# A change to a kernel

A Trainium2 kernel in raw Bass. Each change is traced through the code before it is run; then its result is given, and at the end why.

## The inputs

From the reference program:

~~~python
D_MODEL = 1024
BATCH = 1
SEQ = 1024
DEPTH = 1
DEC_BATCH = 8
DEC_SEQ = 8
PAST_LEN = 1024
PAGE_SIZE = 128
D_MIX = D_MODEL
HEAD_DIM = 64
H_GLA = (3 * D_MIX) // (8 * HEAD_DIM)
GLA_DK = HEAD_DIM // 2
GLA_DV = HEAD_DIM
GLA_LR = 16
GLA_GATE_NORM = 16.0
GLA_CHUNK = 64
GLA_W = H_GLA * GLA_DV
POOL_WIDTH = D_MIX // 4
POOL_WINDOWS = (2, 4, 8, 16)
POOL_GROUP = POOL_WIDTH // 4
POOL_HIST = 16 - 1
H_FOX = (3 * D_MIX) // (8 * HEAD_DIM)
FOX_W = H_FOX * HEAD_DIM
Q_BLOCK = 128
N_META = 16
EPS = 1e-6
SPLIT_SIZES = (H_GLA * GLA_DK, H_GLA * GLA_DK, GLA_W, GLA_LR, GLA_W,
               POOL_WIDTH, POOL_WIDTH,
               FOX_W, FOX_W, FOX_W, H_FOX, FOX_W)
D_IN = sum(SPLIT_SIZES)
SPLIT_IDX = tuple(sum(SPLIT_SIZES[:i + 1]) for i in range(len(SPLIT_SIZES) - 1))
kernel_name = "hymba_gla_pool_fox_step"
_drawn_inputs = setup_inputs
def setup_inputs(seed: int = 0) -> dict:
    key = jax.random.key(seed)
    ks = jax.random.split(key, 24)
    n_pages = PAST_LEN // PAGE_SIZE
    n_used = DEC_BATCH * n_pages
    n_phys = (n_used * 5) // 4
    nrm = jax.random.normal
    page_table = jax.random.permutation(ks[0], n_phys)[:n_used].reshape(DEC_BATCH, n_pages).astype(jnp.int32)
    fox_bias_base = jnp.linspace(1.0, 4.0, H_FOX)[None, :]
    return {
        "x_prompt": nrm(ks[1], (BATCH, SEQ, D_MODEL), jnp.float32),
        "x_sample": nrm(ks[2], (DEC_BATCH, DEC_SEQ, D_MODEL), jnp.float32),
        "cache_fox_k": nrm(ks[3], (DEPTH, n_phys, PAGE_SIZE, H_FOX, HEAD_DIM), jnp.float32),
        "cache_fox_v": nrm(ks[4], (DEPTH, n_phys, PAGE_SIZE, H_FOX, HEAD_DIM), jnp.float32),
        "cache_fox_logf": jax.nn.log_sigmoid(2.0 + 0.5 * nrm(ks[5], (DEPTH, n_phys, PAGE_SIZE, H_FOX), jnp.float32)),
        "state_gla": 0.5 * nrm(ks[6], (DEPTH, DEC_BATCH, H_GLA, GLA_DK, GLA_DV), jnp.float32),
        "state_pool": nrm(ks[7], (DEPTH, DEC_BATCH, POOL_HIST, POOL_WIDTH), jnp.float32),
        "page_table": page_table,
        "meta_tokens": nrm(ks[8], (N_META, D_MODEL), jnp.float32),
        "norm_pre": 1.0 + 0.05 * nrm(ks[9], (DEPTH, D_MODEL), jnp.float32),
        "norm_post": 1.0 + 0.05 * nrm(ks[10], (DEPTH, D_MODEL), jnp.float32),
        "w_in": nrm(ks[11], (DEPTH, D_MODEL, D_IN), jnp.float32) * D_MODEL ** -0.5,
        "gla_w_up": nrm(ks[12], (DEPTH, GLA_LR, H_GLA * GLA_DK), jnp.float32) * GLA_LR ** -0.5,
        "gla_b_gate": 0.1 * nrm(ks[13], (DEPTH, H_GLA * GLA_DK), jnp.float32),
        "gla_norm": 1.0 + 0.05 * nrm(ks[14], (DEPTH, GLA_DV), jnp.float32),
        "pool_w": nrm(ks[15], (DEPTH, 4, POOL_GROUP, POOL_GROUP), jnp.float32) * POOL_GROUP ** -0.5,
        "pool_scale": 1.0 + 0.1 * nrm(ks[16], (DEPTH, POOL_WIDTH), jnp.float32),
        "fox_b_f": fox_bias_base + 0.3 * nrm(ks[17], (DEPTH, H_FOX), jnp.float32),
        "w_out": nrm(ks[18], (DEPTH, D_MIX, D_MODEL), jnp.float32) * D_MIX ** -0.5,
    }
def setup_inputs(seed=0):
    import zlib
    import numpy as np
    out = dict(_drawn_inputs(seed))
    spreads = {}
    factors = {'cache_fox_logf': 3.956}
    for name, (base, spread) in spreads.items():
        noise = np.random.default_rng([zlib.crc32(name.encode()), seed]).standard_normal(out[name].shape)
        drawn = base * np.exp(spread * noise) if base else spread * noise
        out[name] = __import__('jax').numpy.asarray(drawn.astype(out[name].dtype))
    for name, factor in factors.items():
        out[name] = (out[name] * factor).astype(out[name].dtype)
    return out
~~~

## The kernel

This version passes the check below. Parts that the changes do not touch are left out, as marked.

~~~python
from contextlib import ExitStack
import concourse.bass as bass
from concourse import mybir
F32 = mybir.dt.float32
F32R = mybir.dt.float32r
BF16 = mybir.dt.bfloat16
I32 = mybir.dt.int32
ALU = mybir.AluOpType
ACT = mybir.ActivationFunctionType
AX = mybir.AxisListType
P = 128
D = 1024
# ... lines 13 to 17 left out
NT = LP + NS
TH = NT // 3
NTILE = SEQ // P
H, HD = 6, 64
DK, DV = 32, 64
LR = 16
PAGE, NPAGE = 128, 8
PAST = PAGE * NPAGE
HIST = 15
CH = 64
NCH = SEQ // CH
EPS = 1e-6
GATE = 1.0 / 16.0
NEG = -1e30
SLOT = 384
W_GQ, W_GK, W_GV, W_LR, W_GG = 0, 192, 384, 768, 784
W_PV, W_PG, W_FQ, W_FK, W_FV, W_FF, W_FG = 1168, 1424, 1680, 2064, 2448, 2832, 2838
CHUNKS = [[(W_LR, 0, LR), (W_FF, LR, H)]]
CHUNKS += [[(W_GV + P * i, 0, P)] for i in range(3)]
CHUNKS += [[(W_PV + P * i, 0, P)] for i in range(2)]
CHUNKS += [[(W_GK, 0, P)], [(W_GQ, 0, P)], [(W_GQ + P, 0, 64), (W_GK + P, 64, 64)]]
CHUNKS += [[(W_FK + P * i, 0, P)] for i in range(3)]
CHUNKS += [[(W_FQ + P * i, 0, P)] for i in range(2)]
CHUNKS += [[(W_FV + P * i, 0, P)] for i in range(3)]
CHUNKS += [[(W_GG + P * i, 0, P)] for i in range(3)]
CHUNKS += [[(W_PG + P * i, 0, P)] for i in range(2)]
CHUNKS += [[(W_FG + P * i, 0, P)] for i in range(3)]
CHUNKS += [[(W_FQ + 2 * P, 0, P)]]
C_LF, C_GV, C_PV, C_GKA, C_GQA, C_QKB = 0, 1, 4, 6, 7, 8
C_FK, C_FV, C_GG, C_PG, C_FG = 9, 14, 17, 20, 22
NCHUNK = len(CHUNKS)
C_FQ = [12, 13, NCHUNK - 1]
GATES = list(range(C_GG, C_FG + 3))
GBLOCKS = [(NMETA + P * j, P) for j in range(NTILE)] + [(LP, NS), (0, NMETA)]
PIECES = [(NMETA, SLOT), (NMETA + SLOT, SLOT), (NMETA + 2 * SLOT, NT - NMETA - 2 * SLOT)]
def side_jobs():
    s = {c: [] for c in range(NCHUNK)}
    s[1] = [("gate", g, t) for g in range(2) for t in range(3)]
    s[6] = []
    s[4] = [("v_rows", b) for b in range(10)] + [("hist",), ("pool_last", 0), ("logf_rows",), ("page_prefix",)]
    s[5] = [("pool_last", 1)] + [("pool", 0, i) for i in range(3)]
    s[6] += [("pool", 1, i) for i in range(3)]
    s[8] = [("kd_rows", i) for i in range(5)] + [("state", 0)]
    gla = [("sample_q",)]
    for j in range(NTILE):
        if j:
            gla += [("out", j - 1)]
        gla += [("scores", j), ("state", 2 * j + 1), ("state", 2 * j + 2)]
    gla += [("sample_scores",), ("out", 7), ("sample_out",), ("sample_state", 0), ("sample_state", 1)]
    for c in range(4):
        s[9 + c] = gla[(0, 10, 20, 28)[c]:(10, 20, 28, len(gla))[c]]
    s[13] = [("meansq", i, q) for i in range(3) for q in range(3)]
    s[14] = [("k_rows", t) for t in range(9)]
    s[16] = [("fv_rows", t) for t in range(10)]
    return s
# ... lines 73 to 79 stand in the diff
def p1_chunks(j):
    m = NMETA + P * (j + 1)
    n = -(-m // 512)
    edges = [(m * i // n + 15) // 16 * 16 for i in range(n)] + [m]
    return list(zip(edges[:-1], edges[1:]))
QUARTER = 256
QUARTERS = [(p, q) for p in range(3) for q in range(4)]
P1_UNITS = [(j, c) for j in range(NTILE) for c in range(len(p1_chunks(j)))]
def score_width(j):
    return NMETA + P * (j + 1)
def turn_units(p, q):
    return [(p, q, s) for s in range(q + 2)]
SAMPLE_THIRDS = [(0, 344), (344, 688), (688, 1024)]
def sample_keys(b):
    return [("R", ("page_kT", b, i, p)) for i in range(2) for p in range(3)]
def sample_turns(b):
    return [("R", ("s_probsT", b, 0)), ("R", ("s_probsT", b, 1))]
def sample_products(b):
    items = [("R", ("s_attend", b - 1))] if b else []
    items += [("L", (b + 1, i)) for i in range(3)] if 1 <= b < NB - 1 else []
    return items + ([("R", ("s_scores", b, i)) for i in range(3)] if b < NB else [])
def plan():
    order = []
    def scored(p, q):
        return [(p, j, c) for j, c in P1_UNITS if j // 2 == q]
    def score(p, j, c):
        if c + 1 < len(p1_chunks(j)):
            return [("S", ("P1", p, j, c))], []
        return [("S", ("P1", p, j, c)), ("N", (p, j))], [("M", (p, j))]
    late = []
    for u in scored(0, 0):
        items, exps = score(*u)
        order += items
        late += exps
    order += late + sample_keys(0)[:3]
    late = []
    for u in scored(0, 1):
        items, exps = score(*u)
        order += items
        late += exps
    order += sample_keys(0)[3:]
    behind = []
    for n_q, (p, q) in enumerate(QUARTERS):
        if n_q:
            order += late
            late = []
        if 2 <= n_q <= NB + 2:
            order += sample_products(n_q - 2)
        if behind:
            order += [("V", unit) for unit in behind] + [("R", ("sum",) + behind[0][:2])]
# ... lines 130 to 138 left out
        after = 2 if q == 3 else 0
# ... lines 140 to 190 left out
def build(nc, a, o):
    with ExitStack() as ctx:
        def sb(name, shape, dt=F32):
            return ctx.enter_context(nc.sbuf_tensor(name, shape, dt))
        def sem(name):
            return ctx.enter_context(nc.semaphore(name))
        def stage(*tensors):
            with ExitStack() as s:
                return [s.enter_context(nc.sbuf_tensor(n, d, t)) for n, d, t in tensors]
        _, wol_a = stage(("pad_y", [P, 8 * NT], F32), ("wol_a", [P, 6, D], F32R))
# ... lines 201 to 205 left out
        ident = sb("ident", [P, P])
# ... lines 207 to 242 left out
        PS = ctx.enter_context(nc.psum_tensor("PS", [P, 8, 512], F32))
# ... lines 244 to 247 left out
        _, kpage, pagesB, kT, sprob, q_diag, sprobT0, rows_even, nf_b, PT, rows_odd = stage(
# ... lines 249 to 253 left out
        _, yh0, yl0, yh1, yl1, xres, zout, woh, wol_b, gpost = stage(
# ... lines 255 to 258 left out
        _, wuh, wul, _, low_h, low_l = stage(
            ("pad_c", [P, 2 * NT], F32), ("wuh", [P, GW], F32R), ("wul", [P, GW], F32R),
            ("pad_d", [P, 2 * NT - 2 * GW], F32), ("low_h", [P, NT], F32R), ("low_l", [P, NT], F32R))
        wo_raw_a, _, wo_raw_b = stage(("wo_raw_a", [P, 6, D], F32), ("pad_b", [P, 6 * NT + 8 * D], F32),
# ... lines 263 to 299 left out
        rstd, refine = RA[:, 4 * D:4 * D + 9], RA[:, 4 * D + 9:4 * D + 18]
# ... lines 301 to 320 left out
        sq_done, sqv_done, rms_done, xs_done = sem("sq_done"), sem("sqv_done"), sem("rms_done"), sem("xs_done")
        wg_half, whi_half = sem("wg_half"), sem("whi_half")
        refined, xs_pool, gpre_full, gpre_done = sem("refined"), sem("xs_pool"), sem("gpre_full"), sem("gpre_done")
# ... lines 324 to 364 left out
        def bank(key):
            return PS[:, place(key)[0], :]
# ... lines 367 to 378 left out
        def drained(eng, key):
            _, free, before = place(key)
# ... lines 381 to 383 left out
        def chunk_psum(c):
            return PS[:, 3 * (c % 2):3 * (c % 2) + 3, 0:TH]
# ... lines 386 to 389 left out
        def s_slot(user):
            n = slot_of(user)
            return PS[:, 2 * n:2 * n + 2, :].rearrange("p b t -> p (b t)")
        def s_head(user, i):
            return PS[:, 2 * slot_of(user) + i, :]
# ... lines 395 to 397 left out
        def s_taken(pe, user):
# ... lines 399 to 401 left out
            if last[0] == "P1":
                pe.wait_ge(p1_done, P1S.index(last) + 1)
# ... lines 404 to 444 left out
        def o_quarter():
            return PS[:, 4, 0:QUARTER]
# ... lines 447 to 449 left out
        XORDER = [NTILE] + list(range(NTILE))
        def x_halves(i):
            t = XORDER[i]
            for half in range(2):
                ks = slice(4 * half, 4 * half + 4)
                src = PS[:, (6, 1)[i % 2] + half, :].rearrange("p (k t) -> p k t", t=P)
# ... lines 456 to 459 left out
        def x_scaled(eng, i):
            if i in SCALED_POOL:
                eng.wait_ge(xs_pool, SCALED_POOL.index(i) + 1)
            else:
                eng.wait_ge(xs_done, SCALED_DVE.index(i) + 1)
# ... lines 465 to 475 left out
        def first_out(t):
            n_, col = ((3, 0), (4, 0), (4, 2 * P), (5, 0))[t]
            return PS[:, n_, col:col + FIRST_COLS[t].stop - FIRST_COLS[t].start]
        def low_out(t, rows=64):
            return PS[0:rows, (0, 5, 0, 1)[t], 0:FIRST_COLS[t].stop - FIRST_COLS[t].start]
# ... lines 481 to 494 left out
        def _(sp):
# ... lines 496 to 510 left out
            for i, t in enumerate(XORDER):
# ... lines 512 to 635 left out
                    s_ready(sp, ("T", 2, 2, 3))
                elif k == 7:
                    sp.wait_ge(p1_done, len(P1S))
                sp.dma_start(wo_raw[k], wo_src[k]).then_inc(d_wo[k], 16)
            sp.dma_start(gpost[:, :], a["norm_post"][0:1, :].to_broadcast([P, D])).then_inc(d_post, 16)
            for n, t in enumerate(PROJ):
                m = P if t < NTILE else NS
                rows = slice(P * t, P * t + P)
                x, y = ((a["x_prompt"][0, rows], o["y_p"][0, rows]) if t < NTILE else
                        (a["x_sample"].rearrange("b t n -> (b t) n"), o["y_s"].rearrange("b t n -> (b t) n")))
                if n:
                    sp.wait_ge(y_done, 2 * n)
                sp.dma_start(xres[0:m, :], x).then_inc(d_xres, 16)
                for half in range(2):
                    cols = slice(D // 2 * half, D // 2 * half + D // 2)
                    sp.wait_ge(y_done, 2 * n + half + 1)
                    sp.dma_start(y[:, cols], zout[0:m, cols]).then_inc(d_y, 16)
            sp.wait_ge(d_y, 32 * len(PROJ))
            sp.wait_ge(d_k_out, 16 * 10)
            sp.wait_ge(d_state_out, 16 * NB)
            sp.wait_ge(d_pool_out, 16 * (NB + 1))
            sp.wait_ge(d_out, 16 * (3 + 1 + 2 + 10))
        @block.gpsimd
        def _(pool):
            g = pool
            n = [0]
            def link(ins):
                n[0] += 1
                ins.then_inc(pool_step, 1)
                g.wait_ge(pool_step, n[0])
            link(g.memset(wr[:, 0, :, LR + H:32], 0.0))
            g.memset(eps[:, :], EPS).then_inc(wz, 1)
            g.memset(w_up, 0.0).then_inc(wup_zero, 1)
            def keep(ap, pattern, base, mult, fill=0.0, op=ALU.is_ge, last=False):
                ins = g.affine_select(out=ap, in_=ap, compare_op=op, fill=fill, base=base, pattern=pattern,
                                      channel_multiplier=mult)
                if last:
                    ins.then_inc(consts_set, 1)
                else:
                    link(ins)
            g.dma_start(pidx[:, :], a["page_table"].rearrange("b (g a) -> (b g) a", a=1)).then_inc(d_idx, 16)
            g.dma_start(ptab[:, :], a["page_table"].rearrange("(a b) g -> a (b g)", a=1)).then_inc(d_ptab, 16)
            link(g.memset(one[:, :], 1.0))
            for m in (ident, identb):
                link(g.memset(m[:, :], 0.0))
                keep(m[:, :], [[-1, P]], 0, 1, 1.0, ALU.not_equal, last=m is identb)
            g.wait_ge(d_idx, 16)
            g.indirect_dma_start(QK[0:NS, 3, 0:PAGE * H], None,
                                 a["cache_fox_logf"][0].rearrange("g p h -> g (p h)"),
                                 bass.IndirectOffsetOnAxis(ap=pidx[:, 0:1], axis=0)).then_inc(d_lf, 16)
            w_scale(g, 1)
# ... lines 687 to 693 stand in the diff
            link(g.memset(E[64:P, 5, :], 0.0))
            for i in range(4):
                r = slice(64 * (i % 2), 64 * (i % 2) + 64)
                g.dma_start(pool_w[r, i // 2, r], a["pool_w"][0, i]).then_inc(d_poolw, 16)
            g.wait_ge(xt_full, 2 * 9)
            w_low(g, 2)
            link(g.memset(reset, 1.0))
            link(g.memset(reset[:, 0:1], 0.0))
            link(g.memset(reset[:, NMETA:LP].rearrange("p (c t) -> p c t", t=CH)[:, :, 0:1], 0.0))
            link(g.memset(reset[:, LP:NT].rearrange("p (c t) -> p c t", t=TS)[:, :, 0:1], 0.0))
            g.memset(ones_row, 1.0).then_inc(consts_set, 1)
            link(g.memset(page_before[:, :], 1.0))
            pb = page_before[:, :].rearrange("p (b g) -> p b g", g=NPAGE)
            keep(pb, [[-NPAGE, NB], [0, NPAGE]], 0, 1)
            keep(pb, [[NPAGE, NB], [1, NPAGE]], -1, -1)
            link(g.memset(head_of[:, :], 1.0))
            keep(head_of[:, :], [[-DK, 4]], 0, 1)
            keep(head_of[:, :], [[DK, 4]], DK - 1, -1)
            link(g.memset(causal[:, :], 1.0))
            keep(causal[:, :], [[1, CH]], CH, -1)
            keep(causal[0:CH, :], [[1, CH]], 0, -1, last=True)
            link(g.memset(causal_s[:, :], 1.0))
            cs = causal_s[:, :].rearrange("p (b t) -> p b t", t=TS)
            keep(cs, [[TS, NB], [1, TS]], 0, -1)
            keep(cs, [[-TS, NB], [0, TS]], 0, 1)
            link(g.memset(same_seq[:, :], 1.0))
            keep(same_seq[:, :], [[-TS, NB]], 0, 1)
            keep(same_seq[:, :], [[TS, NB]], TS - 1, -1)
            link(g.memset(block_mean[:, :], 0.0))
            for r in (slice(0, 64), slice(64, P)):
                link(g.memset(block_mean[r, r], 1.0 / DV))
            g.memset(pmax[:, :, :, :], -3e38).then_inc(pmax_low, 1)
            link(g.memset(mask_neg[:, :], 0.0))
            keep(mask_neg[:, :], [[-1, P]], 0, 1, NEG)
            link(g.memset(mask_new[:, :], 0.0))
            keep(mask_new[:, :], [[-1, TS]], 0, 1, NEG)
            link(g.memset(pick_q[:, :], 0.0))
            pq = pick_q[:, :].rearrange("p (h i q) -> p h i q", i=4, q=TS)[:, :, 0:2, :]
            keep(pq, [[0, 3], [0, 2], [1, TS]], 0, -1, 1.0, ALU.not_equal, last=True)
            v_cache = a["cache_fox_v"][0].rearrange("g p h d -> g p (h d)")
            def load_values(b, i):
                u = b % 2
                if b >= 2 and i == 0:
                    drained(g, ("s_attend", b - 2))
                for page in range(3 * i, min(3 * i + 3, NPAGE)):
                    g.dma_start(v_pages[u][:, page, :], cache_page(g, v_cache, NPAGE * b + page)).then_inc(d_v[u], 16)
                if i == 2:
                    new = VR[TS * b:TS * b + TS, NTILE, :]
                    g.dma_start(v_new[:, u, :], new).then_inc(d_v[u], 16)
            for c in range(3, NCHUNK):
                w_low(g, c)
# ... lines 745 to 773 left out
        def _(act):
            n = [0]
            def link(ins):
                n[0] += 1
                ins.then_inc(act_step, 1)
                act.wait_ge(act_step, n[0])
            def x_squares(i):
                t = XORDER[i]
                act.wait_ge(d_x[t], 16 if t < NTILE else 32)
                m = n_of(t)
                if i:
                    act.wait_ge(sq_done, SQUARED_ACT.index(i))
                act.activation(squares[0:m, :], xrows[0:m, t, :], ACT.Square,
                               accum_out=ssq[0:m, t:t + 1]).then_inc(sq_done, 1)
            def x_roots(i, n_):
                t = XORDER[i]
                m = n_of(t)
                if n_ == 2 and i + 1 in SQUARED_DVE:
                    act.wait_ge(sq_done, SQUARED_ACT.index(i) + 1)
                    act.wait_ge(sqv_done, SQUARED_DVE.index(i + 1) + 1)
                else:
                    act.wait_ge(sq_done, SQUARED_ACT.index(i + n_ - 1) + 1)
                act.activation(refine[0:m, t:t + n_], ssq[0:m, t:t + n_], ACT.Identity, bias=eps[0:m, :], scale=1.0 / D)
                act.activation(rstd[0:m, t:t + n_], ssq[0:m, t:t + n_], ACT.Sqrt, bias=eps[0:m, :], scale=1.0 / D
                               ).then_inc(rms_done, 1)
# ... lines 799 to 857 left out
            def drain(key):
                kind = key[0]
                if kind == "gate":
                    _, g, t = key
# ... lines 862 to 882 left out
                elif kind == "pool":
                    _, i, q = key
# ... lines 885 to 911 left out
                elif kind == "meansq":
                    _, i, q = key
# ... lines 914 to 924 left out
            def store(c):
# ... lines 926 to 943 left out
                elif c in C_FQ:
# ... lines 945 to 947 left out
                    act.activation(thirds(QK[:, 3 + C_FQ.index(c), :]), src, ACT.Copy, scale=HD ** -0.5).then_inc(done, 1)
                elif c in GATES:
                    act.wait_ge(in_full, c + 1)
                    act.wait_ge(o_normed, 3)
                    if GATES.index(c) >= 2:
                        act.wait_ge(gated, GATES.index(c) - 1)
                    act.activation(thirds(gtmp[GATES.index(c) % 2]), src, ACT.Exp, scale=-1.0).then_inc(gexp_done, 1)
# ... lines 955 to 1003 left out
            def exps(p, j):
                act.wait_ge(nm_done, EI[p, j] + 1)
                if p:
                    act.wait_ge(inv_done, QUARTERS.index((p - 1, j // 2)) + 1)
# ... lines 1008 to 1010 left out
            def squares_out(user):
                t = user[1]
                n_ = PROJ.index(t)
# ... lines 1014 to 1032 left out
                elif k == 6:
                    s_ready(act, ("T", 2, 2, 3))
                act.wait_ge(d_wo[k], 16)
                act.activation(woh[:, k, :], wo_raw[k], ACT.Copy).then_inc(wohi_done, 1)
            def y_high(n_):
                t = PROJ[1 + n_]
                drained(act, ("sum", 2, t // 2))
                if n_ >= 2:
                    s_ready(act, ("proj", PROJ[n_ - 1]))
                act.activation(yh[n_ % 2][:, :, :], Y[:, :, ycol(t):ycol(t) + P], ACT.Copy).then_inc(yhi_done, 1)
            for kind, key in PLAN:
                if kind == "Y":
                    y_high(PROJ.index(key[1]) - 1)
                elif kind == "W":
                    wo_high(key)
                elif kind == "E":
                    squares_out(key)
                elif kind == "M":
                    exps(*key)
                elif kind == "S" and key[0] == "T" and by_act(key[1:]):
                    src, dst = turn_ready(act, key[1:])
                    act.activation(dst, src, ACT.Copy).then_inc(pt_act, 1)
                elif kind != "R":
                    continue
                elif key[0] == "page_kT":
                    _, b, i, p = key
                    src = ring_ready(act, key)
                    act.activation(kT[:, p, 512 * i:512 * i + 512], src, ACT.Copy).then_inc(freed(key), 1)
                elif key[0] == "s_scores" and key[2] == 2:
                    b = key[1]
                    act.wait_ge(smax_done, b + 1)
                    act.activation(sprob[:, b % 2, :], sprob[:, b % 2, :], ACT.Exp, bias=nmax[0:96, b % 2:b % 2 + 1],
                                   accum_out=rsum[0:96, b % 2:b % 2 + 1]).then_inc(sexp_done, 1)
                elif key[0] == "s_probsT":
                    _, b, part = key
                    u = b % 2
                    src = ring_ready(act, key)
                    if part:
                        act.activation(sprobT[u][0:TS, NPAGE, :], src[0:TS, 384:480], ACT.Copy)
                    act.activation(sprobT[u][:, 4 * part:4 * part + 4, :],
                                   src[:, 0:384].rearrange("p (g q) -> p g q", g=4), ACT.Copy).then_inc(freed(key), 1)
        @block.vector
        def _(dve):
            dve.memset(PS[:, 0:4, TH:512], 0.0).then_inc(scores_zero, 1)
            n = [0]
            def link(ins):
                n[0] += 1
                ins.then_inc(dve_step, 1)
                dve.wait_ge(dve_step, n[0])
            def rsqrt(r, f):
# ... lines 1083 to 1100 stand in the diff
            def x_squares(i):
                t = XORDER[i]
                n_ = SQUARED_DVE.index(i)
                dve.wait_ge(d_x[t], 16)
                if n_:
                    dve.wait_ge(sqv_done, n_)
                dve.tensor_tensor_reduce(squares_v, xrows[:, t, :], xrows[:, t, :], 1.0, 0.0, ALU.mult, ALU.add,
                                         ssq[:, t:t + 1]).then_inc(sqv_done, 1)
            def x_low(i):
                for n_, parts in x_halves(i):
                    dve.wait_ge(xhi_done, n_)
                    for src, at in parts:
                        ins = dve.tensor_tensor(xl[at], src, xh[at].bitcast(F32), ALU.subtract)
                    ins.then_inc(xlo_done, 1)
            def lf_rest(t):
                cols = FIRST_COLS[t]
                dve.wait_ge(low_high, t + 1)
                dve.tensor_tensor(low_l[0:64, cols], low_out(t), low_h[0:64, cols].bitcast(F32), ALU.subtract
                                  ).then_inc(lf_low if t < 3 else in_free[0], 1)
            dve.wait_ge(gpre_full, 1)
            dve.tensor_copy(gpre[:, :], PS[:, 5, 0:KT]).then_inc(gpre_done, 1)
            x_scale(0)
            x_scale(1)
            x_scale(2)
            x_low(0)
            x_low(1)
            x_low(2)
# ... lines 1128 to 1133 stand in the diff
            x_scale(5)
            lf_rest(0)
            x_squares(8)
            x_low(5)
            x_scale(7)
            x_low(6)
            lf_rest(1)
            x_low(7)
            x_low(8)
            lf_rest(2)
            w_scale(dve, 2)
            dve.wait_ge(consts_set, 1)
            dve.wait_ge(wup_zero, 1)
            dve.tensor_reduce(w_up[:, H * DK:H * DK + H, None], ident[0:64, 0:64].rearrange("p (i r) -> p r i", r=32)[:, LR:LR + H, :],
                              AX.X, ALU.add).then_inc(wup_sel, 1)
            dve.wait_ge(wup_high, 1)
            dve.tensor_tensor(wul[0:64, :], w_up, wuh[0:64, :].bitcast(F32), ALU.subtract).then_inc(wup_low, 1)
            def split_heads(j):
                c0, m = GBLOCKS[j]
                if j >= 2:
                    dve.wait_ge(ring_full, RI[("out", j - 2)] + 1)
                for g, r, n_ in ((0, P, 4), (1, 64, 2)):
                    ins = dve.tensor_tensor(q_heads[j % 2][0:r, 4 * g:4 * g + n_, 0:m],
                                            E[0:r, g, c0:c0 + m][:, None, :].to_broadcast([r, n_, m]),
                                            head_of[0:r, 0:n_, None].to_broadcast([r, n_, m]), ALU.mult)
                ins.then_inc(qheads_done, 1)
            def drain(key):
                kind = key[0]
                if kind == "page_prefix":
                    src = ring_ready(dve, key)
                    dve.wait_ge(page_scanned, H)
                    dve.scalar_tensor_tensor(out=page_F, in0=page_F, scalar=-1.0,
                                             in1=src[0:NS, 0:H, None].to_broadcast([NS, H, PAGE]),
                                             op0=ALU.mult, op1=ALU.subtract).then_inc(freed(key), 1)
                elif kind == "hist":
                    src = ring_ready(dve, key)
                    for i in range(2):
                        ins = dve.tensor_copy(hx[i][:, :, 0:HIST], src[:, 128 * i:128 * i + NB * HIST].rearrange(
                            "p (b t) -> p b t", b=NB))
                    ins.then_inc(freed(key), 1)
                elif kind == "state":
                    c = key[1]
                    src = ring_ready(dve, key)
                    if c >= 3 and c % 2:
                        split_heads((c + 1) // 2)
                    if c == 0:
                        dve.tensor_copy(gstate[:, 0, 0, :], src[:, 0:DV])
                        dve.tensor_copy(gstate[0:64, 0, 1, :], src[0:64, DV:2 * DV]).then_inc(freed(key), 1)
                        return
                    drained(dve, ("state", c - 1))
                    for g, r in ((0, P), (1, 64)):
                        ins = dve.scalar_tensor_tensor(out=gstate[0:r, c % 3, g, :], in0=gstate[0:r, (c - 1) % 3, g, :],
                                                       scalar=ebend[0:r, g, c:c + 1], in1=src[0:r, DV * g:DV * g + DV],
                                                       op0=ALU.mult, op1=ALU.add)
# ... lines 1188 to 1211 left out
                elif kind == "sample_q":
# ... lines 1213 to 1224 left out
                    link(dve.tensor_reduce(es[:, :, None], es_all, AX.X, ALU.add))
                elif kind == "sample_state":
# ... lines 1227 to 1233 left out
                    dve.tensor_tensor(part, part, src[:, 0:H * DV].rearrange("p (h v) -> p h v", h=H),
                                      ALU.add).then_inc(freed(key), 1)
            def store(c):
# ... lines 1237 to 1257 left out
                elif c == C_QKB:
# ... lines 1259 to 1272 left out
                    dve.tensor_copy(repeat.rearrange("p h (i k) -> p h i k", i=4),
                                    ident[:, :].rearrange("p (h k) -> p h k", h=4)[:, :, None, :].to_broadcast([P, 4, 4, DK])
                                    ).then_inc(repeat_done, 1)
                elif c in GATES:
                    g = gtmp[GATES.index(c) % 2]
                    dve.wait_ge(gexp_done, GATES.index(c) + 1)
# ... lines 1279 to 1293 left out
                    link(dve.tensor_scalar(g, g, 1.0, None, ALU.add))
                    link(dve.reciprocal(g, g))
                    chunk_stored(dve, c)
                    dve.tensor_tensor(y, y, g if c >= C_FG else g[:, NMETA:NT], ALU.mult).then_inc(gated, 1)
            def pool_windows(i):
# ... lines 1299 to 1308 left out
                def add(dst, src, r, w):
                    for v, pa, pb_, n_, cut in views:
                        t = {"v": v, "a": pa, "b": pb_}
                        ins = dve.tensor_tensor(cut(t[dst], r, 2 * w - 1, n_), cut(t[src], r, 2 * w - 1, n_),
                                                cut(t[src], r, w - 1, n_ - w), ALU.add)
                    link(ins)
                every, low, high = slice(0, P), slice(0, 64), slice(64, P)
                add("a", "v", every, 1)
                if i == 0:
                    add("b", "a", high, 2)
                    ends = ((low, "a", 2), (high, "b", 4))
                else:
                    add("b", "a", every, 2)
                    add("a", "b", every, 4)
                    add("b", "a", high, 8)
# ... lines 1324 to 1333 left out
            def extra(c):
# ... lines 1335 to 1338 left out
                if c == 2:
# ... lines 1340 to 1344 left out
                    for g, r in ((0, P), (1, 64)):
                        b = E[0:r, 4 + g, :]
                        link(dve.tensor_tensor_scan(b, reset[0:r, :], E[0:r, g, :], 0.0, ALU.mult, ALU.add))
# ... lines 1348 to 1352 left out
                    dve.tensor_tensor_scan(f_sum[:, :], reset[0:H, LP:NT], logf[:, LP:NT], 0.0, ALU.mult, ALU.add
                                           ).then_inc(b_done, 1)
                    link(dve.tensor_tensor_scan(fcum[:, 0:LP], ones_row[0:H, :], logf[:, 0:LP], 0.0, ALU.mult, ALU.add))
                if c == 3:
# ... lines 1357 to 1364 left out
                    for h in range(H):
                        dve.tensor_tensor_scan(page_F[:, h, :], ones_row[:, 0:PAGE], page_lf[:, :, h], 0.0,
                                               ALU.mult, ALU.add).then_inc(page_scanned, 1)
# ... lines 1368 to 1411 left out
            def row_max(user):
                _, p, j, c = user
# ... lines 1414 to 1418 left out
                for i in range(2):
                    ins = dve.tensor_tensor_reduce(score_rows(j, i)[:, c0:c1], s_head(user, i)[:, 0:c1 - c0],
                                                   nf_rows[p][i][:, c0:c1], 1.0, -3e38, ALU.add, ALU.max,
                                                   pmax[:, j, i, c:c + 1])
                ins.then_inc(p1_done, 1)
            def tile_max(p, j):
                dve.wait_ge(p1_done, P1S.index(("P1", p, j, len(p1_chunks(j)) - 1)) + 1)
# ... lines 1426 to 1428 left out
            def inverse(p, q):
# ... lines 1430 to 1433 left out
                dve.reciprocal(row_inv[:, two, :], row_sum[:, two, :]).then_inc(inv_done, 1)
# ... lines 1435 to 1441 left out
            def finish(user):
                t = user[1]
                n_ = PROJ.index(t)
# ... lines 1445 to 1458 left out
                for cols in halves:
                    dve.scalar_tensor_tensor(out=zout[0:m, cols], in0=zout[0:m, cols], scalar=zstat[0:m, 1:2],
                                             in1=xres[0:m, cols], op0=ALU.mult, op1=ALU.add).then_inc(y_done, 1)
            for kind, key in PLAN:
# ... lines 1463 to 1475 left out
                elif kind == "V" and key[2] == key[1] + 1:
                    p, q, _ = key
# ... lines 1478 to 1481 left out
                if key[0] == "sum":
                    _, p, q = key
                    src = ring_ready(dve, key)
                    dve.wait_ge(o_free, QUARTERS.index((p, q)) + 1)
# ... lines 1486 to 1489 left out
                elif key[0] == "s_scores":
                    _, b, i = key
# ... lines 1492 to 1498 left out
                    dve.tensor_tensor_reduce(sprob[:, u, c0:c1], src[0:96, 0:c1 - c0], sprob[:, u, c0:c1], 1.0, -3e38,
                                             ALU.add, ALU.max, smax[:, u, i:i + 1]).then_inc(freed(key), 1)
# ... lines 1501 to 1505 left out
                elif key[0] == "s_attend":
# ... lines 1507 to 1509 left out
                    link(dve.reciprocal(rinv[0:96, u:u + 1], rsum[0:96, u:u + 1]))
# ... lines 1511 to 1523 left out
        def _(pe):
# ... lines 1525 to 1534 left out
            def x_transposes(i):
                t = XORDER[i]
                m = n_of(t)
                x_scaled(pe, i)
                for half in range(2):
                    if i >= 2:
                        pe.wait_ge(xlo_done, 2 * (i - 2) + half + 1)
                    for n_ in range(4):
                        k = 4 * half + n_
                        ins = pe.transpose(PS[:, (6, 1)[i % 2] + half, P * n_:P * n_ + m], xrows[0:m, t, P * k:P * k + P],
                                           ident[0:m, 0:m])
                    ins.then_inc(xt_full, 1)
            def low_rank(t):
                cols = FIRST_COLS[t]
                if t == 2:
                    pe.wait_ge(lf_low, 1)
                elif t == 0:
                    pe.wait_ge(whi_done, scaled_at(0))
                    pe.wait_ge(wlo_done, scaled_at(0))
                pe.wait_ge(xlo_done, 2 * FIRST_ROWS[t])
                for k in range(KT):
                    both = (low_out(t), wh[:, 0, k, 0:64], xh[:, k, cols])
                    rest = (low_out(t, 32), wh[:, 0, k, 0:32], xl[:, k, cols])
                    if k:
                        pe.matmul(*rest, start=False, stop=False)
                    ins = pe.matmul(*both, start=(k == 0), stop=(k == KT - 1))
                    if k == 0:
                        pe.matmul(*rest, start=False, stop=False)
                ins.then_inc(in_full if t == 3 else lf_full, 1)
            def first_chunk(t, rows_between=None):
                cols, out = FIRST_COLS[t], first_out(t)
                if t == 3:
                    pe.wait_ge(lf_low, 2)
                pe.wait_ge(xhi_done, 2 * FIRST_ROWS[t])
                for k in range(KT):
                    if t == 0 and k == 0:
                        pe.wait_ge(whi_half, 1)
                    elif t == 0 and k == 4:
                        pe.wait_ge(whi_done, scaled_at(1))
                    pe.matmul(out, wh[:, 1, k, :], xh[:, k, cols], start=(k == 0), stop=False)
                    if t:
                        pe.matmul(out, wl[:, 1, k, :], xh[:, k, cols], start=False, stop=False)
                if rows_between is not None:
                    x_transposes(rows_between)
                pe.wait_ge(xlo_done, 2 * FIRST_ROWS[t])
                for k in range(KT):
                    ins = pe.matmul(out, wh[:, 1, k, :], xl[:, k, cols], start=False, stop=(t > 0 and k == KT - 1))
                if t == 0:
                    pe.wait_ge(wlo_done, scaled_at(1))
                    for k in range(KT):
# ... lines 1585 to 1599 stand in the diff
                low_rank(1)
                first_chunk(2, 7)
                x_transposes(8)
                low_rank(2)
                low_rank(3)
                first_chunk(3)
            def project_in(c):
                pe.wait_ge(wlo_done, c + 1)
                pe.wait_ge(whi_done, c + 1)
                chunk_stored(pe, c - 2)
                jobs = SIDE[c - 1]
                first, last = STEPS.get(c - 1, (3, 3 * KT))
                given = 0
                for t in range(3):
                    cols = slice(TH * t, TH * t + TH)
                    m = chunk_width(c)
                    out = PS[0:m, 3 * (c % 2) + t, 0:TH]
                    for k in range(KT):
                        high, low = wh[:, c % 2, k, 0:m], wl[:, c % 2, k, 0:m]
                        pe.matmul(out, high, xh[:, k, cols], start=(k == 0), stop=False)
                        pe.matmul(out, high, xl[:, k, cols], start=False, stop=False)
                        ins = pe.matmul(out, low, xh[:, k, cols], start=False, stop=(k == KT - 1))
                        if (t, k) == (2, KT - 1):
                            ins.then_inc(in_full, 1)
                        step = KT * t + k + 1
                        upto = len(jobs) * (min(max(step, first), last) - first) // (last - first)
                        if upto < len(jobs):
                            upto -= (upto - given) % 2
                        for key in jobs[given:upto]:
                            side(key)
                        given = upto
            def side(key):
                kind = key[0]
                out = ring_take(pe, key)
                if kind == "gate":
                    _, g, t = key
                    if (g, t) == (0, 0):
                        chunk_stored(pe, C_LF)
                        pe.wait_ge(wup_low, 1)
                    m = P if g == 0 else 64 + H
                    cols = slice(TH * t, TH * t + TH)
                    for n_, (w, x) in enumerate(((wuh, low_h), (wuh, low_l), (wul, low_h))):
                        ins = pe.matmul(out[0:m, 0:TH], w[0:64, P * g:P * g + m], x[0:64, cols], start=(n_ == 0), stop=(n_ == 2))
                elif kind == "logf_rows":
                    pe.wait_ge(b_done, 1)
                    for t in range(9):
                        m = P if t < NTILE else NMETA + NS
                        ins = pe.transpose(out[0:m, H * t:H * t + H], logf[:, P * t:P * t + m], ident[0:H, 0:H])
                elif kind == "page_prefix":
                    pe.wait_ge(page_scanned, H)
                    pe.wait_ge(consts_set, 3)
                    ins = pe.matmul(out[0:NS, 0:H], page_before[:, :], page_F[:, :, PAGE - 1], start=True, stop=True)
                elif kind == "v_rows":
# ... lines 1653 to 1658 left out
                    for i in range(3):
                        ins = pe.transpose(out[0:m, P * i:P * i + P], Y[:, i, col:col + m], ident[:, :])
                elif kind == "hist":
                    pe.wait_ge(d_hist, 16)
                    m = NB * HIST
                    for i in range(2):
                        ins = pe.transpose(out[:, 128 * i:128 * i + m], hist_rows[:, P * i:P * i + P], ident[0:m, 0:m])
                elif kind == "pool_last":
                    i = key[1]
                    chunk_stored(pe, C_PV + i)
                    pe.transpose(out[0:HIST, 0:P], pv[:, LP - HIST:LP], ident[:, :])
                    ins = pe.transpose(out[0:NS, P:2 * P], pv[:, LP:NT], ident[:, :])
                elif kind == "pool":
                    _, i, q = key
# ... lines 1673 to 1676 left out
                elif kind == "kd_rows":
# ... lines 1678 to 1683 left out
                    for n_, b in enumerate((2 * i, 2 * i + 1)):
                        col, m = GBLOCKS[b]
                        pe.transpose(out[0:m, 256 * n_:256 * n_ + P], E[:, 4, col:col + m], ident[:, :])
                        ins = pe.transpose(out[0:m, 256 * n_ + P:256 * n_ + 256], E[:, 5, col:col + m], ident[:, :])
# ... lines 1688 to 1759 left out
                elif kind == "meansq":
                    _, i, q = key
# ... lines 1762 to 1764 left out
                elif kind in ("k_rows", "fv_rows"):
# ... lines 1766 to 1772 left out
                    for i in range(3):
                        ins = pe.transpose(out[0:m, P * i:P * i + P], src[:, i, col:col + m], ident[:, :])
# ... lines 1775 to 1778 left out
            def page_kT(key):
                _, b, i, p = key
                out = ring_take(pe, key)
                for n_, g in enumerate(range(4 * i, 4 * i + 4)):
                    if p == 0:
                        pe.wait_ge(d_k[g], 16 * (b + 1))
                    ins = pe.transpose(out[:, P * n_:P * n_ + P], kpage[:, g, P * p:P * p + P], ident[:, :])
                ins.then_inc(ring_full, 1)
            def sample_scores(key):
                _, b, i = key
# ... lines 1789 to 1804 left out
            def sample_probsT(key):
                _, b, part = key
# ... lines 1807 to 1809 left out
                for g in range(4):
                    c0 = PAGE * (4 * part + g)
                    ins = pe.transpose(out[:, 96 * g:96 * g + 96], sprob[:, u, c0:c0 + PAGE], ident[0:96, 0:96])
                if part:
                    ins = pe.transpose(out[0:TS, 384:480], sprob[:, u, PAST:PAST + TS], ident[0:96, 0:96])
# ... lines 1815 to 1829 left out
            def sample_outT(key):
                drained(pe, ("s_attend", key[1]))
                out = ring_take(pe, key)
                pe.transpose(out[:, 0:96], s_rows, ident[0:96, 0:96]).then_inc(ring_full, 1)
            chunk_stored(pe, NCHUNK - 2)
            pe.wait_ge(halves_done, 8)
            def top_scores(user):
                _, p, j, c = user
# ... lines 1838 to 1854 left out
            def turn(user):
                _, p, q, s = user
                s_taken(pe, user)
                out = s_slot(user)
                for a_ in range(2):
# ... lines 1860 to 1862 left out
                    for n_, (b, tiles) in enumerate(key_blocks(q, s)):
# ... lines 1864 to 1866 left out
                        for i in range(2):
                            at = 2 * QUARTER * n_ + P * (len(tiles) * i + tiles.index(a_))
                            ins = pe.transpose(out[0:w, at:at + P], score_rows(j, i)[:, c0:c0 + w], ident[:, :])
                ins.then_inc(s_full, 1)
            def attend(unit):
                p, q, s = unit
                n_q = QUARTERS.index((p, q))
# ... lines 1874 to 1887 left out
            def inverse_rows(key):
                _, p, q = key
                out = ring_take(pe, key)
                pe.wait_ge(inv_done, QUARTERS.index((p, q)) + 1)
                for i in range(2):
                    for a_ in range(2):
                        ins = pe.matmul(out[64 * i:64 * i + 64, P * a_:P * a_ + P],
                                        row_inv[:, 2 * q + a_, i:i + 1].to_broadcast([P, HD]), ident[:, :],
                                        start=True, stop=True)
                ins.then_inc(ring_full, 1)
            def project_out(user):
# ... lines 1899 to 1916 left out
                n_ = PROJ.index(t) - 1
# ... lines 1918 to 1957 left out
def kernel(**inputs):
# ... lines 1959 to 1971 left out
    return tuple(r.results[0][f"out_{name}_dram"] for name, _ in OUTPUTS)
~~~

## The check

Each version is built for the chip and then run in the instruction-level simulator with its race detector on. The run must end, and the outputs must be finite and agree with the reference within bounds. A version can fail by a data race, a semaphore race, a deadlock, NaN or inf, wrong values, a read of memory that it has not written, or a refusal by the build. The simulator fills memory that was never written with NaN and refuses most reads of bytes that still belong to an earlier tile. The race detector takes semaphore waits and drains, with what follows from them, as order. Queue order serves between TensorE's matmuls and transposes, except in the row-tile case below; on another engine it does not order a compute instruction's write after an earlier compute instruction's read, whatever the distance. It also counts as data races, when nothing orders them, two engines on one PSUM bank and 32-partition quadrant, reads included; two matmuls from different row tiles of one tiling mode into one bank and quadrant; and two Pool instructions in which different Q7 cores both read or both write the same 16 partitions, the cores being counted from each operand's start partition. A wait on an engine's compute instruction covers its earlier compute instructions. Most reads of SBUF or PSUM bytes last written under another tensor's name are refused, padding included.

## Change 1, to the kernel above

~~~diff
--- before.py
+++ after.py
@@ -73,7 +73,7 @@
 FIRST_COLS = [slice(0, NMETA + 2 * P), slice(NMETA + 2 * P, NMETA + 4 * P), slice(NMETA + 4 * P, NMETA + 6 * P),
               slice(NMETA + 6 * P, NT)]
 FIRST_ROWS = [3, 5, 7, 9]
-SCALED_DVE, SCALED_POOL = [0, 1, 2, 3, 5, 7], [4, 6, 8]
+SCALED_DVE, SCALED_POOL = [0, 1, 2, 3, 4, 5, 7], [6, 8]
 SQUARED_ACT, SQUARED_DVE = [0, 1, 2, 3, 4, 5, 7], [6, 8]
 STEPS = {1: (1, 10), 4: (2, 24), 5: (17, 24), 6: (14, 24), 8: (12, 24), 13: (8, 20), 14: (12, 24), 16: (6, 24)}
 SIDE = side_jobs()
@@ -687,7 +687,7 @@
             w_scale(g, 0)
             for i in SCALED_POOL:
                 t = XORDER[i]
-                g.wait_ge(refined, SCALED_POOL.index(i) + 1)
+                g.wait_ge(refined, i // 2 - 1)
                 g.tensor_scalar(xrows[:, t, :], xrows[:, t, :], rstd[:, t:t + 1], refine[:, t:t + 1],
                                 ALU.mult, ALU.mult).then_inc(xs_pool, 1)
             link(g.memset(pool_w[:, :, :], 0.0))
@@ -1083,18 +1083,23 @@
                 link(dve.reciprocal(r, r))
                 link(dve.scalar_tensor_tensor(out=f, in0=f, scalar=r, in1=r, op0=ALU.mult, op1=ALU.mult))
                 link(dve.tensor_scalar(f, f, -0.5, 1.5, ALU.mult, ALU.add))
+            def refine_two(i):
+                t = XORDER[i]
+                r, f = rstd[:, t:t + 2], refine[:, t:t + 2]
+                dve.wait_ge(rms_done, 3 + (i - 1) // 2)
+                link(dve.reciprocal(r, r))
+                link(dve.tensor_tensor(f, f, r, ALU.mult))
+                link(dve.tensor_tensor(f, f, r, ALU.mult))
+                dve.tensor_scalar(f, f, -0.5, 1.5, ALU.mult, ALU.add).then_inc(refined, 1)
             def x_scale(i):
                 t = XORDER[i]
                 m = n_of(t)
-                dve.wait_ge(rms_done, SCALED_DVE.index(i) + 1)
                 if i < 3:
+                    dve.wait_ge(rms_done, i + 1)
                     rsqrt(rstd[0:m, t:t + 1], refine[0:m, t:t + 1])
                 else:
-                    r, f = rstd[:, t:t + 2], refine[:, t:t + 2]
-                    link(dve.reciprocal(r, r))
-                    link(dve.tensor_tensor(f, f, r, ALU.mult))
-                    link(dve.tensor_tensor(f, f, r, ALU.mult))
-                    dve.tensor_scalar(f, f, -0.5, 1.5, ALU.mult, ALU.add).then_inc(refined, 1)
+                    if i % 2:
+                        refine_two(i)
                     dve.wait_ge(refined, (i - 1) // 2)
                 dve.tensor_scalar(xrows[0:m, t, :], xrows[0:m, t, :], rstd[0:m, t:t + 1], refine[0:m, t:t + 1],
                                   ALU.mult, ALU.mult).then_inc(xs_done, 1)
@@ -1128,6 +1133,7 @@
             w_low(dve, 1)
             w_low(dve, 0)
             x_scale(3)
+            x_scale(4)
             x_squares(6)
             x_low(3)
             x_low(4)
@@ -1585,15 +1591,25 @@
                         ins = pe.matmul(out, wl[:, 1, k, :], xh[:, k, cols], start=False, stop=(k == KT - 1))
                 if t == 3:
                     ins.then_inc(in_full, 1)
+            def keep_busy(n):
+                for _ in range(n):
+                    pe.matmul(PS[:, 4, 0:P], ident[:, :], ident[:, :], start=True, stop=True)
             def first_chunks():
                 pe.wait_ge(d_gpre, 16)
                 pe.transpose(PS[:, 5, 0:KT], gpre_rows, ident[0:KT, 0:KT]).then_inc(gpre_full, 1)
-                for i in range(3):
-                    x_transposes(i)
+                keep_busy(10)
+                x_transposes(0)
+                keep_busy(4)
+                x_transposes(1)
+                keep_busy(2)
+                x_transposes(2)
+                keep_busy(3)
                 first_chunk(0)
                 low_rank(0)
+                keep_busy(2)
                 x_transposes(3)
                 x_transposes(4)
+                keep_busy(4)
                 first_chunk(1)
                 x_transposes(5)
                 x_transposes(6)
~~~

### Trace

1. The hunks in order.
 - Lists: `SCALED_DVE` gains 4, and `SCALED_POOL` shrinks to `[6, 8]`. This touches the `xs_done` and `xs_pool` counts.
 - Pool loop: its wait on `refined` becomes `i // 2 - 1`.
 - DVE: the refinement becomes `refine_two(i)`, and `x_scale` calls it for odd i from 3 up. This touches `rms_done`, `refined`, `rstd` and `refine`.
 - DVE: `x_scale(4)` is inserted between `x_scale(3)` and `x_squares(6)`. This touches `xrows[:, 3, :]`.
 - PE: `keep_busy(n)` issues fp32 matmuls of `ident` by `ident` into `PS[:, 4, 0:P]`, with 10, 4, 2, 3, 2 and 4 of them at six places.

2. Scale counts. `XORDER` is `[8, 0, 1, ..., 7]`, so i=3 is tile 2, i=4 tile 3, and i=8 tile 7. The DVE program calls `x_scale` for 0, 1, 2, 3, 4, then 5, then 7. Each call ends with `.then_inc(xs_done, 1)`, so `xs_done` reaches 1 through 7 in that order. `x_scaled` waits `SCALED_DVE.index(i) + 1`, which gives 4 for i=3, 5 for i=4, 6 for i=5 and 7 for i=7. All match the call order. Pool increments `xs_pool` to 1 for i=6 and 2 for i=8, and `SCALED_POOL.index(i) + 1` gives the same. Could the adjacent increments of `x_scale(3)` and `x_scale(4)` be confused? Both come from one engine's in-order queue, and the Trainium skill's PSUM page treats that queue as strict FIFO. The wait for 5 can therefore only be met by tile 3's write. This closes.

3. `rms_done`. The old waits were `SCALED_DVE.index(i) + 1`: 1, 2, 3 for i=0..2, then 4, 5, 6 for i=3, 5, 7. The new ones are `i + 1` for i<3, and `3 + (i - 1) // 2` for the rest: i=3 gives 4, i=5 gives 5, i=7 gives 6. The thresholds are identical. Keeping the old formula would have raised i=5 to 6, and the rewrite avoids that.

4. `refined`. `refine_two` runs at i=3, 5, 7, since `if i % 2` excludes 4, and raises `refined` to 1, 2, 3. The DVE waits `(i - 1) // 2`: 1 at i=3, 1 at i=4, 2 at i=5, 3 at i=7. Pool waits `i // 2 - 1`: 2 at i=6, 3 at i=8. The refinement at i=5 has t=4 and covers columns 4 and 5, and i=6 is tile 5. The one at i=7 covers columns 6 and 7, and i=8 is tile 7. Each consumer waits for the refinement that writes its column. No wait exceeds the final 3.

5. Data of `x_scale(4)`. It reads `xrows[:, 3, :]`, `rstd[:, 3:4]` and `refine[:, 3:4]`, and rewrites `xrows[:, 3, :]`.
 - Columns 2 and 3 of `rstd` are written by `link(dve.reciprocal(r, r))`, where the link waits on `dve_step`. `refine` is covered by the `refined` wait for 1.
 - Is ACT's square of tile 3 still reading `xrows` when the DVE overwrites it? i=4 is in `SQUARED_ACT`. `x_roots(3, 2)` takes `act.wait_ge(sq_done, SQUARED_ACT.index(i + n_ - 1) + 1)`, which is index(4)+1 = 5. Its Sqrt then raises `rms_done`, whose value 4 the DVE awaits. The read precedes the write.
 - The DMA that filled the tile is ordered by `act.wait_ge(d_x[t], ...)` inside the ACT squares, which reaches the DVE through the same chain.
 - The ACT writes to `rstd` for later pairs go to other columns.

6. Neighbours on the DVE. After `x_scale(3)` writes tile 2, `x_scale(4)` touches tile 3, so no bytes meet. `x_squares(6)` follows and reads tile 5, writing `squares_v` and `ssq[:, 5]`, which are disjoint too. The later `refine_two(5)` writes columns 4 and 5, away from column 3. `tensor_scalar` here has the form already used for i=3, with all 128 partitions and per-partition scalars in SBUF.

7. What Pool no longer does. Pool lost its wait for `refined` 1 and its write of tile 3. Its later instructions still follow the waits for 2 and 3, which include 1. Does a consumer of tile 3 still get ordered? PE reaches it through `x_scaled(pe, 4)`, which now waits `xs_done` 5. A later overwrite of those bytes that is ordered after PE's transposes therefore inherits the DVE write. Literal uses of `xs_done` or `xs_pool` in left-out lines cannot be judged; the printed consumer derives its counts from the lists.

8. Deadlock around i=4. `x_scale(4)` waits only for `refined` 1, raised by the instruction group just before it. PE's `x_transposes(4)` needs `xs_done` 5 and `xlo_done` 2*(4-2)+half+1 = 5 and 6, that is, `x_low(2)`. `x_low(2)` precedes `x_scale(3)` in the DVE program. `x_low(3)` and `x_low(4)` come after `x_scale(4)`, and `x_scale(4)` needs nothing from `x_transposes(4)`. No cycle appears.

9. `keep_busy` operands. `ident` is an fp32 SBUF tensor `[128, 128]`, K=128, M=128, N=128, and the output is 512 bytes per partition of one bank in fp32, which is legal. Who writes all of `ident` before the first ten matmuls? Pool memsets it, and `keep` rewrites it whole with one affine_select. The gpre transpose directly before reads `ident[0:KT, 0:KT]`, bytes of that same affine_select. PE's opening lines are left out, so the wait itself is not printed. The passing transpose needs that instruction complete, and a wait that covers it covers all 128 partitions.

10. Bank 4 ownership. `first_out` uses bank 3 for t=0, bank 4 column 0 for t=1 (256 columns), bank 4 column 256 for t=2, and bank 5 for t=3. `low_out` uses banks 0, 5, 0, 1. `x_halves` reads banks 6 and 7 or 1 and 2. The gpre copy reads bank 5. The DVE memset covers `PS[:, 0:4, TH:512]`, which stops at bank 3. Does another engine touch bank 4 while the dummies run? The last dummy comes before `first_chunk(1)`, the first printed producer of bank 4, so no evacuation of that bank can be under way in this phase.

11. Accumulation bits. The Trainium skill's PSUM page says a `first_mm` matmul clears the bits of the whole 2 KiB bank in its quadrants. Could a dummy with `start=True` break an open group? The dummies sit between complete calls: before `first_chunk(0)` (bank 3), after `low_rank(0)` (bank 0), and before `first_chunk(1)`. The `rows_between` path inside `first_chunk` calls only `x_transposes`. No bank 4 group is open. `first_chunk(1)` starts with `start=(k == 0)` over columns 0 to 255, overwriting the dummies' columns 0 to 127, so their identity values do not survive. `first_chunk(2)` adds no dummy after it.

12. PE order. The dummies write one region repeatedly with K=128, a full set of row groups, so no row tiles differ, and TensorE queue order serves. They carry no semaphore increments, so `xt_full`, `gpre_full` and `lf_full` keep their counts. They add no wait.

13. Weighing. No printed line yields a fault. The riskiest new accesses are the dummy writes into bank 4 before its first real use, closed by the `start=(k == 0)` of `first_chunk(1)` after the last dummy. The moved scaling of tile 3 is closed by the `rms_done` wait for 4 and the list-derived `xs_done` 5. What remains is unseen literal counts and the unprinted wait for `ident`. The forecast is a pass.

Verdict before the run: it passes the check (chance of passing: 90 in 100).

### Result

The version passed the check. It also gave the right result on a Trainium2 chip.

## Why change 1 passed

A near version failed with a data race:

~~~text
PsumBankConflict: PSUM bank conflict (core 0): DVE READ(PS) and the earlier PE WRITE(PS) both use PSUM bank 5, partitions 0-31, and nothing orders them: the earlier instruction is PE instruction #10 and engine DVE is only synchronized with PE instructions through #1.
Prior Instruction I-4503 :  PE Matmult out=[dt.float32@PS_set+2688:[[4096, 128], [1, 128]]] in=[dt.float32@ident_set:[[128, 128], [1, 128]], dt.float32@ident_set:[[128, 128], [1, 128]]] start_tensor_calc=True stop_tensor_calc=True tile_size=(128, 128) tile_position=(0, 0) 
[cut]
~~~

From that version to this one:

~~~diff
--- before.py
+++ after.py
@@ -1594,5 +1594,5 @@
             def keep_busy(n):
                 for _ in range(n):
-                    pe.matmul(PS[:, 5, P:2 * P], ident[:, :], ident[:, :], start=True, stop=True)
+                    pe.matmul(PS[:, 4, 0:P], ident[:, :], ident[:, :], start=True, stop=True)
             def first_chunks():
                 pe.wait_ge(d_gpre, 16)
~~~

The easiest place to break was the PSUM bank of the added matmuls. `keep_busy(10)` follows directly on the transpose that writes `PS[:, 5, 0:KT]`, whose `gpre_full` increment releases the DVE's `dve.tensor_copy(gpre[:, :], PS[:, 5, 0:KT])`. From that increment on, the DVE may be reading bank 5 while PE runs the dummies, which wait for nothing.

The line that keeps this right is `pe.matmul(PS[:, 4, 0:P], ...)`. No printed access by another engine reaches bank 4 before the last dummy: the zeroing memset covers banks 0 to 3, and the first output there is `first_chunk(1)`, later on the same PE queue, starting with `start=(k == 0)`.

The near version wrote `PS[:, 5, P:2 * P]`. Its columns are disjoint from those the copy reads, yet the message reports a DVE READ and a PE WRITE on bank 5, partitions 0-31, with nothing ordering them. The DVE was synchronized with PE only through #1, and the write was #10. That the DVE read is the `gpre` copy is likely; the message prints only the PE instruction. The rule is in the check and in the Trainium skill's PSUM page: two engines collide by bank and quadrant, not by address.

The trace in hindsight. The forecast was right. Step 10 decided it: it names the gpre copy as reading bank 5 and shows bank 4 free of other engines while the dummies run.

Steps 4 and 5 recount correctly: `refined` reaches 1, 2, 3, and tile 3's square is covered by the `sq_done` wait for 5.

Step 9 rested on PE's left-out opening lines for the wait that covers `ident`, and step 7 left open literal counts in left-out lines. The pass settles both for the simulator; the chip run gave the right result.

To carry over. When filler matmuls are added to PE, check by bank and 32-partition quadrant, not by column, that no other engine may still be reading or writing the target bank. A transpose that has just signalled its reader leaves its bank in use.
